# A change to a kernel

A Trainium2 kernel in Tile. Each change is traced through the code before it is run; then its result is given, and at the end why.

## The inputs

From the reference program:

~~~python
D_MODEL = 1024
BATCH = 1
SEQ = 256
DEPTH = 1
GRID_W = 64
N_MEM = 256
EPS = 1e-6
ATT_HEADS = 8
ATT_KV_HEADS = 2
ATT_HEAD_DIM = 64
ATT_WIDTH = ATT_HEADS * ATT_HEAD_DIM
KV_WIDTH = ATT_KV_HEADS * ATT_HEAD_DIM
ROPE_THETA = 10000.0
Q_BLOCK = 128
SGU_GROUPS = 4
SGU_WIDTH = 512
SGU_GROUP_CH = SGU_WIDTH // SGU_GROUPS
SGU_CHUNK = 128
IN_COLS = ATT_WIDTH + 2 * KV_WIDTH + 2 * SGU_WIDTH + 2 * D_MODEL
X_HEADS = 4
X_HEAD_DIM = 128
X_WIDTH = X_HEADS * X_HEAD_DIM
N_GROUPS = 4
EXPERTS_PER_GROUP = 4
N_EXPERTS = N_GROUPS * EXPERTS_PER_GROUP
TOP_K = 2
D_EXPERT = 512
DEPTH_2 = 2
N_MIXERS = 4
HEADS_PER_GROUP = 4
GROUP_WIDTH = D_MODEL // N_MIXERS
HD = GROUP_WIDTH // HEADS_PER_GROUP
MIX_WIDTH = N_MIXERS * GROUP_WIDTH
NSA_HEADS = HEADS_PER_GROUP
NSA_CMP_LEN = 32
NSA_CMP_STRIDE = 16
NSA_CMP_HIDDEN = 4 * HD
NSA_SEL_LEN = 64
NSA_TOPK = 16
NSA_WINDOW = 512
DIFF_HEADS = HEADS_PER_GROUP
DIFF_QK_DIM = HD // 2
DIFF_V_DIM = HD
GLA_HEADS = HEADS_PER_GROUP
HG_DK = HD
def setup_inputs(seed=0):
    out = dict(first_inputs(seed))
    for name, value in second_inputs(seed + 1).items():
        if name != "x":
            out[name + "_2"] = value
    return out
def setup_inputs(seed=0):
    import zlib
    import numpy as np
    out = dict(_drawn_inputs(seed))
    spreads = {}
    factors = {'nsa_qk_gain_2': 3.591,
     'diff_qk_gain_2': 3.562,
     'gla_norm_2': 2.947,
     'hgrn_norm_2': 3.634,
     'ple_norm_2': 19.249,
     'diff_lambda_2': 2.776,
     'diff_norm_2': 4.055}
    for name, (base, spread) in spreads.items():
        noise = np.random.default_rng([zlib.crc32(name.encode()), seed]).standard_normal(out[name].shape)
        drawn = base * np.exp(spread * noise) if base else spread * noise
        out[name] = __import__('jax').numpy.asarray(drawn.astype(out[name].dtype))
    for name, factor in factors.items():
        out[name] = (out[name] * factor).astype(out[name].dtype)
    return out
~~~

## The kernel

This version passes the check below. Parts that the changes do not touch are left out, as marked.

~~~python
import math
from contextlib import ExitStack, contextmanager
from functools import partial
from types import SimpleNamespace
import numpy as np
import concourse.bass as bass
import concourse.tile as tile
from concourse import mybir
from concourse._compat import with_exitstack
F32 = mybir.dt.float32
F32R = mybir.dt.float32r
BF16 = mybir.dt.bfloat16
# ... lines 13 to 19 left out
D = 1024
# ... lines 21 to 44 left out
        same = (r[:, None] // (2 * lv)) == (r[None, :] // (2 * lv))
# ... lines 46 to 93 left out
def _layout(i):
# ... lines 95 to 117 left out
    gu = np.stack([i["w_gate"][0], i["w_up"][0]], 1).reshape(16, 2, 2, 4, 128, 512)
# ... lines 119 to 146 left out
    gu = np.stack([i["moe_w_gate_2"][0], i["moe_w_up_2"][0]], 1).reshape(8, 2, 2, 4, 128, 7, 512)
# ... lines 148 to 161 left out
    def tile(self, shape, dt, name, tag=None, **k):
        return (self.first if (tag or name) in self.early else self.rest).tile(shape, dt, name=name, tag=tag or name, **k)
class _Prog:
    def __init__(self, ctx, tc, io, dump):
        self.tc, self.nc, self.io, self.dump_to = tc, tc.nc, io, dump
# ... lines 167 to 175 left out
        self.sp = None
        pairs = [pool(f"ps{n}", 2, space=PSUM) for n in range(3)]
        ones = [pool(f"ps{n}", 1, space=PSUM) for n in (3, 4)]
        self.psA = _Banks(pairs[0], pairs[1])
        self.psB = _Banks(pairs[2])
# ... lines 181 to 188 left out
        self.ss_n, self.gates = 0, []
        self.side = []
        self.late, self.last_split = [], None
        self.first_norm = False
        self.gcols = self.cp.tile([128, 10, 8], F32, name="gcols")
# ... lines 194 to 202 left out
    def phase(self, name, hl, raw=0, early=(), whole=False, **counts):
        self.counts = counts
        with ExitStack() as ctx:
            pool = lambda n, bufs: ctx.enter_context(self.tc.tile_pool(name=name + n, bufs=bufs))
            first, dead = self.raws, early and pool("_e", 2)
            if raw:
                self.raws = [pool("_r", raw)] * raw + first
            if whole:
                self.raws = self.raws + self.hls
            if hl:
                self.hl = self.hls + [pool("_w", hl)] * hl
            self.sp = _Tiles(early, dead, pool("", 2))
            self.turn_of = self.turn_hl = 0
            yield
            self.raws, self.hl = first, self.hls
        self.sp = None
# ... lines 219 to 224 left out
    def t8(self, name, dt=F32):
        return self.sp.tile([128, 2048], dt, name=name, tag="t8", bufs=self.counts["t8"])
# ... lines 227 to 229 left out
        return self.sp.tile(shape, dt, name=name, tag=tag, bufs=self.counts[tag])
    def bank(self, pool, name):
        return pool.take(name)
# ... lines 233 to 254 left out
    def load_ahead(self, *aps):
        for ap in aps:
            w = self.base.tile([128, 2048], F32, name="raw")
            self.nc.sync.dma_start(w[:, :ap.shape[1]], ap)
            self.ahead.append(w)
# ... lines 260 to 276 left out
        tiles = [self.split(w[:, i * n:(i + 1) * n]) for i in range(2)]
        self.run_late()
        def at(k, c0=0, c1=cols):
# ... lines 280 to 282 left out
    def later(self, chunks, do):
        self.late.append([chunks, do])
    def run_late(self, whole=False):
        due, self.late = self.late, []
        for n, do in due:
            if whole or n <= 1:
                for ins in do():
                    self.behind((ins,), (self.last_split[0 if ins.ins.engine == mybir.EngineType.Activation else 1],))
            else:
                self.late.append([n - 1, do])
    def behind(self, ins, last):
        for i, to in zip(ins, last):
            if not to:
                continue
            self.tc.add_manual_dep(i.ins, to.ins.name, mybir.DependencyInfo(
                mybir.DependencyClass.NoSync, mybir.DependencyReason.DATA), reason="issue order")
# ... lines 299 to 303 left out
    def warm(self, n):
        ps = self.bank(self.psC, "ps_w")
        for _ in range(n):
            ins = self.nc.tensor.matmul(ps, self.still, self.still[:, None, :].to_broadcast([128, 4, 128]), start=True, stop=True)
            self.behind((ins,), (self.mm_ins,))
# ... lines 309 to 314 left out
    def rsqrt(self, dst, src, mul, add, n, pool=False):
# ... lines 316 to 331 left out
    def squares(self, c, n, ts=(0, 1)):
        w = D // n
        for t in ts:
            ins = self.nc.scalar.activation(self.junk[:, :w], self.x[:, t, c * w:(c + 1) * w], AF.Square,
                                            accum_out=self.ss[:, t, c:c + 1])
        self.ss_n = n
        return ins
    def scaled(self, x, ss):
        rs = self.sp.tile([128, 2], F32, name="rs")
        self.rsqrt(rs, ss, 1.0 / D, EPS, 2)
        return self.scale_by(x, rs)
    def scale_by(self, x, rs):
        nc = self.nc
        xs = self.t8("xs").rearrange("p (t d) -> p t d", t=2)
        for c in range(2):
            sl = slice(c * 512, (c + 1) * 512)
# ... lines 348 to 357 left out
    def rms_x(self):
        return self.scaled(self.x, self.sum_x())
    def rstd_x(self):
        rs = self.sp.tile([128, 2], F32, name="rs")
        self.rsqrt(rs, self.sum_x(), 1.0 / D, EPS, 2)
        return rs
# ... lines 364 to 368 left out
    def split_evac(self, hi, lo, src, scale=None):
# ... lines 370 to 372 left out
        return (nc.scalar.activation(hi, src, AF.Identity, scale=scale),
                nc.vector.scalar_tensor_tensor(lo, src, scale, hi.bitcast(F32), op0=ALU.mult, op1=ALU.subtract))
    def transposed(self, xs, gain, pool=None, tag="t8"):
        nc = self.nc
        hi, lo = (self.tn(tag, "xt" + n, [128, 8, 256], F32R) for n in "hl")
        pool = pool or self.psA
        for k2 in range(4):
            ps = self.bank(pool, "ps_tr").rearrange("p (k t) -> p k t", k=2)
            for k in range(2):
                for t in range(2):
                    nc.tensor.transpose(ps[:, k, t * 128:(t + 1) * 128],
                                        xs[:, t, (2 * k2 + k) * 128:(2 * k2 + k + 1) * 128], self.ident)
            for k in range(2):
                kk = 2 * k2 + k
                ins = self.split_evac(hi[:, kk], lo[:, kk], ps[:, k], gain[:, kk:kk + 1])
        self.gates, self.tr_ins = [()] * 2 + [ins] * 8, ins
        return hi, lo
    def part_out(self, w, ps, xt, k0, n, g, first, last):
# ... lines 391 to 395 left out
        if last:
            xs = self.x[:, :, g * 256:(g + 1) * 256]
# ... lines 398 to 400 left out
        ps = self.bank(pool, name).rearrange("p (c t) -> p c t", c=2)
# ... lines 402 to 416 left out
        ps = self.turned(lambda c, t: pr[:, t, c * 128:(c + 1) * 128], "ps_p", self.psS)
# ... lines 418 to 420 left out
    def mixer1(self):
        nc, io = self.nc, self.io
# ... lines 423 to 501 left out
        def rotate():
            qk = v.qk
            ssq = self.sp.tile([128, 2, 10], F32, name="ssq")
            for t in range(2):
                sq = self.sp.tile([128, 10, 64], F32, name="sq", bufs=1)
# ... lines 507 to 512 left out
            for t in range(2):
                sq = self.sp.tile([128, 10, 64], F32, name="sq", bufs=1)
# ... lines 515 to 536 left out
        def head(h):
# ... lines 538 to 548 left out
            for k in range(2):
                for i, a in enumerate((v.p_t, p_t)):
                    sl = slice(64 * i, 64 * i + 64)
                    nc.tensor.matmul(o[sl], v.v[:, k, sl], a[:, k], start=k == 0, stop=k == 1)
            self.split_evac(v.ot[0][:, p], v.ot[1][:, p], o)
        def unit_mix(g2):
# ... lines 555 to 568 left out
            sl = slice(2 * g2, 2 * g2 + 2)
# ... lines 570 to 576 left out
        def merge(mm):
# ... lines 578 to 586 left out
            nc.vector.scalar_tensor_tensor(tmp, v.gates[g][:, m], 1.0, ps, op0=ALU.add, op1=ALU.mult)
            nc.vector.tensor_tensor(tmp[:, 0], tmp[:, 0], tmp[:, 1], op=ALU.add)
            nc.scalar.activation(v.mg[0][:, mm], tmp[:, 0], AF.Copy, scale=0.5)
            nc.vector.scalar_tensor_tensor(v.mg[1][:, mm], tmp[:, 0], 0.5, v.mg[0][:, mm].bitcast(F32),
                                           op0=ALU.mult, op1=ALU.subtract)
        def out(g, i):
            if i == 0:
# ... lines 594 to 596 left out
                v.out.append((w, self.bank(self.psA, "ps_r").rearrange("p (t c) -> p t c", t=2)))
            w, ps = v.out[g]
            self.part_out(self.split(w[:, i * 1024:(i + 1) * 1024]), ps, v.mg, 4 * i, 4, g, i == 0, i == 1)
        def cross_norm():
            self.warm(16)
            v.xt = self.transposed(self.rms_x(), self.gcols[:, 1])
        def cross_q(g):
# ... lines 604 to 606 left out
            nc.scalar.mul(v.q_t[:, 2 * g:2 * g + 2], cols_of(v.xt, io["w_cq"][g], "ps_cq"), 128 ** -0.5)
# ... lines 608 to 616 left out
        def cross_out(i):
            if i == 0:
                v.wc = [self.load(io["w_co"][g].rearrange("p k c -> p (k c)")) for g in range(2)]
                v.pc = [[self.bank(self.psA, "ps_co") for t in range(2)] for g in range(2)]
            for g in range(2):
                w = self.split(v.wc[g][:, i * 1024:(i + 1) * 1024])
                for t in range(2):
# ... lines 624 to 626 left out
                    if i == 1:
                        xs = self.x[:, t, g * 512:(g + 1) * 512]
                        nc.vector.tensor_tensor(xs, xs, v.pc[g][t], op=ALU.add)
                        self.squares(g, 2, (t,))
        steps = dict(mn=mem_norm, xn=norm, ln=unit_norm, tb=tables, ro=rotate, tq=turn_qk, cn=cross_norm)
# ... lines 632 to 642 left out
    def load_consts(self):
        nc, io = self.nc, self.io
        o, w = _COFF["ident"]
        nc.sync.dma_start(self.ident, io["consts"][:, o:o + w])
        nc.sync.dma_start(self.gcols, io["gcols"].rearrange("p (n k) -> p n k", k=8))
    def load_x(self):
        nc, io = self.nc, self.io
# ... lines 650 to 655 left out
    def logits(self, gain, wr, n, xt):
        nc = self.nc
        xt = xt.rearrange("p (k t) -> p k t", k=8)
        lg = self.bank(self.psB, "ps_lg")[:, :2 * n].rearrange("p (t n) -> p t n", t=2)
        for k2 in range(4):
            ps = self.turned(lambda c, t: self.x[:, t, (2 * k2 + c) * 128:(2 * k2 + c + 1) * 128], "ps_tr", self.psA)
            self.xt_ins = (
                nc.scalar.activation(xt[:, 2 * k2], ps[:, 0], AF.Identity, scale=gain[:, 2 * k2:2 * k2 + 1]),
                nc.vector.tensor_scalar(xt[:, 2 * k2 + 1], ps[:, 1], gain[:, 2 * k2 + 1:2 * k2 + 2], None, op0=ALU.mult))
            for k in (2 * k2, 2 * k2 + 1):
                for t in range(2):
                    nc.tensor.matmul(lg[:, t], xt[:, k, t * 128:(t + 1) * 128], wr[:, k], start=k + t == 0, stop=k + t == 8)
# ... lines 668 to 670 left out
    def fill(self, n=1):
        for _ in range(n):
            if self.side:
                self.side.pop(0)()
# ... lines 675 to 707 left out
        ps = self.bank(self.psC, "ps_rk")[:, :2 * n].rearrange("p (t n) -> p t n", t=2)
        before = self.c("before").bitcast(BF16)
# ... lines 710 to 715 left out
    def split_rows(self, rs):
        nc = self.nc
        h = self.sp.tile([128, 2, D], F32R, name="xsh", bufs=1)
        l = self.sp.tile([128, 2, D], F32R, name="xsl", bufs=1)
        for t in range(2):
            for c in range(2):
                sl = slice(c * 512, (c + 1) * 512)
                hi = nc.scalar.activation(h[:, t, sl], self.x[:, t, sl], AF.Copy, scale=rs[:, t:t + 1])
                if t + c == 0:
                    self.behind((hi,), self.xt_ins)
        def low(t, c, last=None):
            sl = slice(c * 512, (c + 1) * 512)
            ins = nc.vector.scalar_tensor_tensor(l[:, t, sl], self.x[:, t, sl], rs[:, t:t + 1], h[:, t, sl].bitcast(F32),
                                                 op0=ALU.mult, op1=ALU.subtract)
            self.behind((ins,), (last,))
            return ins
        return (h, l), low, hi
    def gate_splits(self, rows, low, ev):
        self.last_ev = ev[7]
        self.gates = [(rows, low), (rows, ev[0][1]), (rows, ev[2][1]), (ev[1][0], ev[4][1]), (ev[4][0], ev[6][1]), ev[7]]
    def tokens_of(self, mask, n):
        ps = self.bank(self.psC, "ps_ct")[:, :n]
        for t in range(2):
            self.nc.tensor.matmul(ps, self.c("before").bitcast(BF16)[:, 128:], mask[:, t], start=t == 0, stop=t == 1)
        return ps
    def overflow_flag(self, cnt, rows):
        nc = self.nc
        m = self.small("cnt", 1)
        nc.vector.tensor_reduce(m, cnt, axis=AX.X, op=ALU.max)
# ... lines 745 to 751 stand in the diff
        some = nc.values_load(flag[0:1, 0:1])
        raws, self.raws, ahead, self.ahead = self.raws, [r for r in self.raws if r not in (self.base, self.hls[0])], self.ahead, []
        with tc.If(some > 0):
            idr = self.sp.tile([128, 128], F32R, name="idr", bufs=1)
            nc.vector.tensor_copy(idr, self.ident)
            xt = self.t8("xo").rearrange("p (k t) -> p k t", k=8)
            for k in range(8):
                ps = self.bank(self.psC, "ps_xo")[:, :256]
                for t in range(2):
                    for h in range(2):
                        nc.tensor.matmul(ps[:, t * 128:(t + 1) * 128], parts[h][:, t, k * 128:(k + 1) * 128], idr,
                                         start=h == 0, stop=h == 1)
                nc.scalar.activation(xt[:, k], ps, AF.Identity, scale=gain[:, k:k + 1])
# ... lines 765 to 767 left out
            with tc.For_i(0, n, 1) as e:
                oc = self.sp.tile([128, 2], F32, name="oc")
                nc.sync.dma_start(oc, ov[bass.ds(e, 1)].rearrange("o p t -> (o p) t"))
                y = [self.bank(self.psA, "ps_oy") for _ in range(4)]
                for f in range(nf):
                    acc = []
                    for a, pool in ((0, self.psB), (1, self.psC)):
                        self.turn_of = 0
                        w = [self.load(gu(e, f, a, c)).rearrange("p (k c) -> p k c", k=4) for c in range(2)]
                        pss = [self.bank(pool, "ps_og").rearrange("p (m t) -> p m t", m=2) for _ in range(2)]
                        for m in range(4):
                            for k in range(8):
                                nc.tensor.matmul(pss[m // 2][:, m % 2], w[k // 4][:, k % 4, m * 128:(m + 1) * 128], xt[:, k],
                                                 start=k == 0, stop=k == 7)
                        acc.append(pss)
                    ht = self.t8("hto")[:, :1024].rearrange("p (k t) -> p k t", k=4)
                    for m in range(2):
                        sl = slice(2 * m, 2 * m + 2)
                        nc.scalar.activation(ht[:, sl], acc[0][m], AF.Silu)
                        nc.vector.tensor_tensor(ht[:, sl], ht[:, sl], acc[1][m], op=ALU.mult)
                    for c in range(2):
                        w = self.load(down(e, f, c))
                        for q, k, h, r in self.down_parts(w, nf, c):
                            for t in range(2):
                                nc.tensor.matmul(y[2 * t + h], ht[:, k, t * 128:(t + 1) * 128], r,
                                                 start=f == 0 and k == 0, stop=f == nf - 1 and k == 3)
                for t in range(2):
# ... lines 795 to 801 stand in the diff
        for q in range(4):
            part = w[:, q * 512:(q + 1) * 512]
            yield (q, q, c, part) if nf == 1 else (q, 2 * c + q // 2, q % 2, part)
    def moe1(self):
        nc, io = self.nc, self.io
        gain = self.gcols[:, 3]
        rs = self.rstd_x()
        self.once = [self.t8("x_t")]
        ps = self.logits(gain, self.w_r[0], 20, self.once[0])
        lg = self.small("lg", 2, 20)
        for t in range(2):
            nc.vector.scalar_tensor_tensor(lg[:, t], ps[:, t], rs[:, t:t + 1], self.b_r, op0=ALU.mult, op1=ALU.add)
        parts, low, rows = self.split_rows(rs)
# ... lines 815 to 822 left out
        for t in range(2):
            ins = nc.vector.scalar_tensor_tensor(groups(mask)[:, t], r[:, t, 1:], 1.5, selb[:, t], op0=ALU.is_lt, op1=ALU.mult)
# ... lines 825 to 833 left out
        comb = self.small("comb", 2, 16)
        nc.vector.tensor_tensor(groups(comb), w4[:, :, None, :].to_broadcast(sh), groups(mask), op=ALU.mult)
        self.dump("comb", comb)
        y = [self.bank(self.psA, "ps_y") for _ in range(4)]
        st = {}
        def places(g):
            oh = self.sp.tile([128, 2, 4, 64], F32R, name="oh")
            for t in range(2):
                nc.vector.tensor_tensor(oh[:, t], self.c("slots")[:, None, :64].to_broadcast([128, 4, 64]),
                                        rk[:, t, 4 * g:4 * g + 4, None].to_broadcast([128, 4, 64]), op=ALU.is_equal)
            st["oh", g] = oh
            st["xe", g] = self.t8("xe").rearrange("p (k e s) -> p k e s", k=8, e=4)
        def gather(g, k):
            oh, xe = st["oh", g], st["xe", g]
            ps = self.bank(self.psC if g else self.psG, "ps_ga")[:, :256].rearrange("p (e s) -> p e s", e=4)
            for n, (t, h) in enumerate((t, h) for t in range(2) for h in range(2)):
                nc.tensor.matmul(ps, parts[h][:, t, k * 128:(k + 1) * 128], oh[:, t], start=n == 0, stop=n == 3)
            if k % 2:
                nc.vector.tensor_scalar(xe[:, k], ps, gain[:, k:k + 1], None, op0=ALU.mult)
            else:
                nc.scalar.activation(xe[:, k], ps, AF.Identity, scale=gain[:, k:k + 1])
        def turn(j):
            oh = st["oh", j // 2][:, :, 2 * (j % 2):2 * (j % 2) + 2].rearrange("p t e s -> p t (e s)").bitcast(F32)
            ps = self.bank(self.psC, "ps_oh")
            for t in range(2):
                nc.tensor.transpose(ps[:, t * 128:(t + 1) * 128], oh[:, t], self.ident)
            for t in range(2):
                nc.tensor.matmul(ps[:, 256:258], oh[:, t], comb[:, t, 2 * j:2 * j + 2], start=t == 0, stop=t == 1)
            oht = self.sp.tile([128, 256], F32R, name="oht", bufs=3)
            cw = self.sp.tile([128, 1], F32, name="cw", bufs=3)
            nc.scalar.copy(oht, ps[:, :256])
            for b in range(2):
                r = slice(64 * b, 64 * b + 64)
                nc.scalar.copy(cw[r], ps[r, 256 + b:257 + b])
            st["oht", j] = oht, cw
        def products(ps, xs, aps, first=True, last=True):
            ws = [self.load_halves(ap) for ap in aps]
            for k in range(4):
                for b in range(2):
                    nc.tensor.matmul(ps[64 * b:64 * b + 64], xs(k, b), ws[b][k // 2][:, k % 2 * 512:(k % 2 + 1) * 512],
                                     start=first and k == 0, stop=last and k == 3)
        def up(j, a):
            xe = st["xe", j // 2]
            ps = self.bank(self.psB, "ps_gu")
            for c in range(2):
                products(ps, lambda k, b: xe[:, 4 * c + k, 2 * (j % 2) + b], [io["w_gu1"][2 * j + b, a, c] for b in range(2)],
                         c == 0, c == 1)
                self.fill(2)
# ... lines 882 to 886 left out
        def hidden(j):
# ... lines 888 to 891 left out
            nc.scalar.copy(ht.rearrange("p f s -> p (f s)"), pt)
            st["ht", j] = ht
        def down(j):
            ht = st["ht", j]
            for c in range(2):
                ps = self.bank(self.psC, "ps_d")
                products(ps, lambda k, b: ht[:, k, 64 * b:64 * b + 64], [io["w_d1"][2 * j + b, c] for b in range(2)])
                o = [self.sp.tile([128, 512], F32R, name="oe" + n) for n in "hl"]
# ... lines 900 to 911 left out
        flag = self.overflow_flag(self.tokens_of(mask, 16), 64)
        def second(j):
            up(j, 1)
            self.side.append(partial(turn, j))
            if j == 7:
                self.fill(99)
            if j < 6 and j % 2 == 0:
                places(j // 2 + 1)
                self.side += [partial(gather, j // 2 + 1, k) for k in range(8)]
        def first(j):
            if j % 2 == 0:
                self.fill(99)
            up(j, 0)
        parts_of = {"u": first, "v": second, "h": hidden, "d": down, "s": scatter}
# ... lines 926 to 929 left out
        for t in range(2):
            for c in range(2):
                xs = self.x[:, t, c * 512:(c + 1) * 512]
                nc.vector.tensor_tensor(xs, xs, y[2 * t + c], op=ALU.add)
                self.squares(c, 2, (t,))
        w = io["w_in2_0"].rearrange("g p k c -> g p (k c)")
        self.load_ahead(io["g_final"].broadcast_to([128, D]), w[3], w[4], w[5])
        self.overflow(flag, parts, gain, comb, (rk, 64 - 1000.5), 16, 1,
                      lambda e, f, a, c: io["w_gu1"][bass.ds(e, 1), a, c].rearrange("o p k c -> (o p) (k c)"),
                      lambda e, f, c: io["w_d1"][bass.ds(e, 1), c].rearrange("o p k c -> (o p) (k c)"))
        self.dump("x3", self.x)
    def norm2(self, l, gain):
        nc = self.nc
        if not self.first_norm:
            self.warm(16)
            return self.transposed(self.rms_x(), gain)
        self.first_norm, x = False, self.x
        self.warm(16)
        g = self.load(self.io["g_final"].broadcast_to([128, D]), D)
        ss = self.sum_x()
        rs, rq = (self.sp.tile([128, 2], F32, name="rs") for _ in range(2))
        self.rsqrt(rs, ss, 1.0 / D, EPS, 2)
        for c in range(2):
            for t in range(2):
                sl = slice(c * 512, (c + 1) * 512)
                nc.vector.tensor_tensor(x[:, t, sl], x[:, t, sl], g[:, sl], op=ALU.mult)
                nc.scalar.activation(self.junk[:, :512], x[:, t, sl], AF.Square, accum_out=self.ss[:, t, c:c + 1])
        su = self.sp.tile([128, 2], F32, name="ss")
        nc.vector.tensor_reduce(su, self.ss[:, :, :2], axis=AX.X, op=ALU.add)
        nc.vector.tensor_tensor(rq, rs, rs, op=ALU.mult)
        nc.vector.tensor_tensor(su, su, rq, op=ALU.mult)
        self.rsqrt(rq, su, 1.0 / D, EPS, 2)
        nc.vector.tensor_tensor(rq, rq, rs, op=ALU.mult)
        xs = self.scale_by(x, rq)
        xt = self.transposed(xs, gain)
        for c in range(2):
            for t in range(2):
                sl = slice(c * 512, (c + 1) * 512)
                nc.gpsimd.tensor_scalar(x[:, t, sl], x[:, t, sl], rs[:, t:t + 1], None, op0=ALU.mult)
        return xt
    def head_rstd(self, name, x, d, pool=True):
# ... lines 971 to 973 left out
        for t in range(2):
            sq = self.sp.tile([128, 512], F32, name="hsq", tag="pr", bufs=3)
# ... lines 976 to 980 left out
    def mixer2(self, l):
        nc, io = self.nc, self.io
# ... lines 983 to 995 left out
        xt = self.norm2(l, self.gcols[:, 4 + 3 * l])
# ... lines 997 to 1089 left out
        def gates():
# ... lines 1091 to 1191 left out
        def to_mix(c2):
# ... lines 1193 to 1200 left out
            sl = slice(2 * c2, 2 * c2 + 2)
            self.split_evac(v.mix[0][:, sl], v.mix[1][:, sl], ps)
        def out(g, m):
# ... lines 1204 to 1207 left out
            w, bank, parts, n = v.out[g]
# ... lines 1209 to 1227 left out
    def linear_attention(self, qt, kt, b):
        nc = self.nc
        at = self.sp.tile([128, 8, 3, 128], F32, name="at", tag="at", bufs=1)
        zs, xk = [], []
        for _ in range(2):
# ... lines 1233 to 1240 left out
        def fill_z(z, e, lv, first=False):
            sl = slice(0, lv) if first else slice(lv, 2 * lv)
# ... lines 1243 to 1325 left out
    def compressed(self, l, k2, pos, cw2, gc, q_t, ng, out):
        nc, io = self.nc, self.io
        ps = self.bank(self.psD, "ps_ch").rearrange("p (j c) -> p j c", j=2)
# ... lines 1329 to 1341 left out
        nc.scalar.copy(hid, ps)
        hv = self.sp.tile([128, 2, 4, 32], F32, name="hv", bufs=1)
        self.zero(hv)
        yield
        ps = self.bank(self.psD, "ps_cht")[:, :128].rearrange("p (j c n) -> p j c n", j=2, c=2)
# ... lines 1347 to 1350 left out
        th = self.sp.tile([128, 2, 2, 15], F32, name="hth", bufs=1)
        nc.scalar.activation(th, ps[:, :, :, :15], AF.Tanh, scale=0.5)
        nc.vector.scalar_tensor_tensor(hk, th[:, 0], 1.0, ps[:, 0, :, :15], op0=ALU.add, op1=ALU.mult)
        for c in range(2):
            sh = [128, 4, 15]
            nc.vector.scalar_tensor_tensor(hv[:, c, :, :15], th[:, 1, c, None].to_broadcast(sh), 1.0,
                                           ps[:, 1, c, None, :15].to_broadcast(sh), op0=ALU.add, op1=ALU.mult)
        ps = self.bank(self.psD, "ps_cc")
# ... lines 1359 to 1364 left out
        for h in range(4):
            nc.scalar.copy(vc[32 * h:32 * h + 32, h], ps[32 * h:32 * h + 32, 64:128])
# ... lines 1367 to 1374 left out
        yield
        ps = self.bank(self.psD, "ps_kct")
        nc.tensor.transpose(ps[:, :15], kc.rearrange("p a d -> p (a d)"), self.ident[:15, :15])
        for a in range(2):
            r = slice(64 * a, 64 * a + 64)
            nc.scalar.activation(kct[r, a, :15], ps[r, :15], AF.Identity, scale=gc[r, 3:4])
# ... lines 1381 to 1383 left out
        ps = self.bank(self.psD, "ps_cs")[:, :128].rearrange("p (t h n) -> p t h n", t=2, h=4)
# ... lines 1385 to 1401 left out
        yield
        ps = self.bank(self.psD, "ps_pc")
# ... lines 1404 to 1406 left out
        nc.scalar.copy(pct, ps[:, :256])
        ps = self.bank(self.psD, "ps_co").rearrange("p (c t) -> p c t", c=2)
        for c in range(2):
            nc.tensor.matmul(ps[:, c], vc[:, 2 * c:2 * c + 2].rearrange("p h d -> p (h d)"), pct, start=True, stop=True)
        nc.vector.tensor_tensor(out, out, ps, op=ALU.add)
        yield
# ... lines 1413 to 1420 left out
    def sparse_head(self, q_t, k_t, ng, h):
# ... lines 1422 to 1444 left out
        for br in range(2):
# ... lines 1446 to 1448 left out
            nc.scalar.copy(pts[:, br], ps[:, :3])
        return pts
    def diff_head(self, l, q_t, k_t, lam):
# ... lines 1452 to 1457 left out
        self.behind((nc.vector.tensor_tensor(lm, l4[:, :, 0], l4[:, :, 1], op=ALU.mult),), self.tr_ins[1:])
# ... lines 1459 to 1462 left out
        def head(h):
# ... lines 1464 to 1466 left out
            for c in range(2):
# ... lines 1468 to 1476 left out
                for t in range(2):
                    sl = slice(t * 128, t * 128 + 128 * (t + 1))
                    m = mx[:, 2 * c + t:2 * c + t + 1]
                    nc.vector.tensor_reduce(m, sc[:, sl], axis=AX.X, op=ALU.max, negate=True)
                    nc.scalar.activation(pr[:, sl], sc[:, sl], AF.Exp, bias=m, accum_out=sm[:, 2 * c + t:2 * c + t + 1])
# ... lines 1482 to 1484 left out
            pts = self.sp.tile([128, 2, 3, 128], F32, name="dpt", tag="pt", bufs=3)
            for c in range(2):
                p = prs[c]
                nc.scalar.mul(p[:, :128], p[:, :128], sm[:, 2 * c:2 * c + 1])
                nc.vector.tensor_scalar(p[:, 128:], p[:, 128:], sm[:, 2 * c + 1:2 * c + 2], None, op0=ALU.mult)
                ps = self.bank(self.psS, "ps_dp").rearrange("p (n t) -> p n t", n=4)
                for n in range(3):
                    nc.tensor.transpose(ps[:, n], p[:, n * 128:(n + 1) * 128], self.ident)
# ... lines 1493 to 1527 stand in the diff
                self.squares(g, 4)
            else:
                nc.sync.dma_start(self.out[:, :, sl], self.x[:, :, sl])
        self.dump(f"h{l}c", self.x)
# ... lines 1532 to 1538 stand in the diff
            wg = self.weights(io["w_fg"][j], 8)
            wu = self.weights(io["w_fu"][j], 8)
            hh = self.sp.tile([128, 2, 256], F32R, name="ffh")
            hl = self.sp.tile([128, 2, 256], F32R, name="ffl")
            for m in range(2):
                ps = self.bank(self.psB, "ps_fg").rearrange("p (a t) -> p a t", a=2)
                self.proj_t(ps[:, 0], wg, m, xt, 8)
                self.proj_t(ps[:, 1], wu, m, xt, 8)
                sg = self.sp.tile([128, 256], F32, name="ffs")
                nc.scalar.activation(sg, ps[:, 0], AF.Silu)
                nc.vector.tensor_tensor(sg, sg, ps[:, 1], op=ALU.mult)
                nc.scalar.copy(hh[:, m], sg)
# ... lines 1551 to 1565 stand in the diff
        nc, io = self.nc, self.io
        gain = self.gcols[:, 8]
        rs = self.rstd_x()
        self.once = [self.t8("once"), self.t8("x_t")]
        ps = self.logits(gain, self.w_r[1], 8, self.once[1])
        lg = self.small("lg", 2, 8)
        nc.vector.tensor_tensor(lg, ps, rs[:, :, None].to_broadcast([128, 2, 8]), op=ALU.mult)
        parts, low, rows = self.split_rows(rs)
# ... lines 1574 to 1576 left out
        st = {}
# ... lines 1578 to 1587 left out
        last = nc.vector.tensor_copy(idx, wide)
        def in_order(name, a):
            o = self.small(name, 2, 8)
            for t in range(2):
                ins = nc.vector.tensor_tensor(tmp[:, t], hot, a[:, t, None, :].to_broadcast(sh), op=ALU.mult)
                self.behind((ins,), (last,))
# ... lines 1594 to 1596 left out
        low(1, 0, last)
        rk_o = in_order("rk_o", rk)
        def weigh():
            st["comb"] = comb = self.top2(lg, 8, mask)
            st["comb_o"] = in_order("comb_o", comb)
            nc.vector.tensor_scalar(wide, pos, 4.5, 64.0, op0=ALU.is_lt, op1=ALU.mult)
            past = self.small("past", 2, 8)
            nc.vector.tensor_tensor(past, rk, wide[:, None, :].to_broadcast([128, 2, 8]), op=ALU.subtract)
            nc.vector.tensor_tensor(wide, cnt, wide, op=ALU.subtract)
            st["past"] = past
            st["flag"] = self.overflow_flag(wide, 64)
        _, expert = nc.values_load_multi_w_load_instructions(idx[0:1, :], engines=(mybir.EngineType.SP,), min_val=0, max_val=7)
        def of(name, p, *i):
            return io[name][(bass.ds(expert[p], 1), *i)].rearrange("o p k c -> (o p) k c")
        groups = dict(a=(0, 2, 128), n=(5, 3, 64), b=(2, 2, 128), c=(4, 1, 128))
        def places(g):
            p, n, w = groups[g]
            oh = self.sp.tile([128, 2, n, w], F32R, name="oh", tag="oh", bufs=1)
            ins = nc.vector.tensor_tensor(oh, self.c("slots")[:, None, None, :w].to_broadcast([128, 2, n, w]),
                                          rk_o[:, :, p:p + n, None].to_broadcast([128, 2, n, w]), op=ALU.is_equal)
            st["oh", g] = oh
            if g == "n":
                st["xn"] = self.sp.tile([128, 8, 3, 64], F32, name="xn", bufs=1)
                return ins
            for i in range(n):
                xe = self.t8("xe", F32R)
                st["xe", p + i] = [xe[:, h * 1024:(h + 1) * 1024].rearrange("p (k s) -> p k s", k=8) for h in range(2)]
            return ins
        def gather(g, k):
            p, n, w = groups[g]
            oh = st["oh", g].rearrange("p t e s -> p t (e s)")
            first = g in "an"
            ps = self.bank(self.psG if first else self.psC, "ps_ga")[:, :n * w]
            for i, (t, h) in enumerate((t, h) for t in range(2) for h in range(2)):
                ins = nc.tensor.matmul(ps, parts[h][:, t, k * 128:(k + 1) * 128], oh[:, t], start=i == 0, stop=i == 3)
                if not first:
                    self.behind((ins,), (self.mm_ins,))
            def empty():
                if g == "n":
                    return nc.scalar.activation(st["xn"][:, k].rearrange("p e s -> p (e s)"), ps, AF.Identity, scale=gain[:, k:k + 1]),
                ins = ()
                for i in range(n):
                    xe = st["xe", p + i]
                    ins += self.split_evac(xe[0][:, k], xe[1][:, k], ps[:, i * 128:(i + 1) * 128], gain[:, k:k + 1])
                return ins
            if first:
                return empty()
            self.later(1, empty)
        def turn(p):
            n = 1 if p < 5 else 2
            oh = self.sp.tile([128, 2, n, 128 // n], F32, name="oh1", bufs=1)
            w = 128 // n
            nc.vector.tensor_tensor(oh, self.c("slots")[:, None, None, :w].to_broadcast([128, 2, n, w]),
                                    rk_o[:, :, p, None, None].to_broadcast([128, 2, n, w]), op=ALU.is_equal)
            ps = self.bank(self.psC, "ps_oh")
            for t in range(2):
                nc.tensor.transpose(ps[:, t * 128:(t + 1) * 128], oh[:, t].rearrange("p n s -> p (n s)"), self.ident)
            if n == 1:
                st["oht", p] = oht = self.sp.tile([128, 256], F32R, name="oht", bufs=1)
                nc.scalar.copy(oht, ps[:, :256])
                return
            for b in range(2):
                r = slice(64 * b, 64 * b + 64)
                nc.scalar.copy(ohn[r, b], ps[r, :256])
        def products(out, xs, ws, first, last):
            for k, (x, w) in enumerate(zip(xs, ws)):
                for b in range(2):
                    ins = nc.tensor.matmul(out[64 * b:64 * b + 64], x, w[b], start=first and k == 0, stop=last and k + 1 == len(xs))
                    self.behind((ins,), (self.mm_ins,))
                    self.mm_ins = ins
        def narrow(m):
            both = range(2)
            if m > 0:
# ... lines 1670 to 1672 left out
                for c in both:
                    w = self.load(of("w_d2", 5 + j, f, c).rearrange("p k c -> p (k c)"))
# ... lines 1675 to 1679 left out
            if m < 21:
                j, f = divmod(m, 7)
                if f == 2:
                    self.side.append(partial(turn, 5 + j))
                ps = self.bank(self.psD, "ps_gn")
                for c in both:
                    w = [self.load(of("w_gu2", 5 + j, f, a, c).rearrange("p k c -> p (k c)")) for a in both]
                    products(ps, [st["xn"][:, 4 * c + k, j] for k in range(4)],
                             [[w[b][:, k * 512:(k + 1) * 512] for b in both] for k in range(4)], c == 0, c == 1)
                hn = self.sp.tile([128, 512], F32, name="hn", bufs=1)
                self.later(ahead, lambda: (nc.scalar.copy(hn, ps),))
                turns.append(partial(turn_hn, hn))
        def turn_hn(hn):
            ps = turned(hn).rearrange("p (k b s) -> p k b s", k=4, b=2)
            htn = st["htn"] = self.sp.tile([128, 4, 64], F32, name="htn", bufs=1)
            self.later(ahead - 1, lambda: (nc.scalar.activation(htn, ps[:, :, 0], AF.Silu),
                                           nc.vector.tensor_tensor(htn, htn, ps[:, :, 1], op=ALU.mult)))
        def turned(h):
            ps = self.bank(self.psC, "ps_ht")
            for k in range(4):
                ins = nc.tensor.transpose(ps[:, k * 128:(k + 1) * 128], h[:, k * 128:(k + 1) * 128], self.ident)
                self.behind((ins,), (self.mm_ins,))
            return ps
        def up(n):
# ... lines 1704 to 1706 left out
            for a in range(2):
                for c in range(2):
# ... lines 1709 to 1717 left out
                    else:
                        self.fill()
                if a == 0:
                    self.later(ahead - 1, lambda ps=ps: (nc.scalar.activation(h, ps, AF.Silu),))
                else:
                    self.later(ahead - 1, lambda ps=ps: (nc.vector.tensor_tensor(h, h, ps, op=ALU.mult),))
            st["h", n] = h
        def turn_h(n):
# ... lines 1726 to 1729 left out
            self.later(ahead - 1, lambda: self.split_evac(*(t.rearrange("p k s -> p (k s)") for t in ht), ps))
            st["ht", n] = ht
        def down(n):
            p, f = divmod(n, 7)
            if f == 0:
                st["yd", p] = [self.bank(self.psB, "ps_yd") for _ in range(2)]
            yd, ht = st["yd", p], st["ht", n]
            for c in range(2):
                w = self.weights(of("w_d2", p, f, c), 2)
# ... lines 1739 to 1742 left out
                if c == 0:
                    self.fill()
            if f == 6:
                finish(p, yd)
        def finish(p, yd):
            st["o", p] = []
            def empty(y):
                o = [self.sp.tile([128, 512], F32R, name="oe" + i, tag="oe", bufs=3) for i in "hl"]
                st["o", p].append(o)
                return self.split_evac(o[0], o[1], y)
            for c, y in enumerate(yd):
                self.later(1 + c, partial(empty, y))
            self.side += [partial(scatter, p, c, t) for c in range(2) for t in range(2)]
        def scatter(p, c, t):
            ps = self.bank(self.psC, "ps_sc")
            if len(st["o", p]) <= (c if p < 5 else 0):
                self.run_late(True)
            oht, o = (st["oht", p], st["o", p][c]) if p < 5 else (ohn[:, c], st["o", p][0])
            for i in range(2):
                ins = nc.tensor.matmul(ps, oht[:, t * 128:(t + 1) * 128], o[i], start=i == 0, stop=i == 1)
                self.behind((ins,), (self.mm_ins,))
# ... lines 1764 to 1773 stand in the diff
        ev = [gather("a", k) for k in range(8)]
        places("n")
        evn = [gather("n", k) for k in range(8)]
        self.gates = [(evn[7][0], ev[7][3])]
        ohn = self.sp.tile([128, 2, 256], F32R, name="ohn", bufs=1)
        nc.gpsimd.memset(ohn.bitcast(F32), 0.0)
        at = {(1, 2): "b", (3, 2): "c"}
        for n in range(36):
            if n < 35:
# ... lines 1783 to 1785 left out
                if f == 4:
                    self.side.append(partial(turn, p))
                if (p, f) in at:
                    self.fill(99)
                    g = at[p, f]
                    places(g)
                    self.side += [partial(gather, g, k) for k in range(8)]
                up(n)
            else:
# ... lines 1795 to 1814 stand in the diff
    p.out = out
    def block1():
        with p.phase("mix1", 1, **MIX1):
            p.mixer1()
        with p.phase("moe1", 0, raw=6, whole=True, t8=3):
            p.moe1()
    def layer0():
        with p.phase("mix2_0", 0, **MIX2):
            p.first_norm = not start
            p.mixer2(0)
        with p.phase("ffn", 4, t8=3):
            p.ple(0, p.ffn())
    def layer1():
# ... lines 1828 to 1836 stand in the diff
    for f in (block1, layer0, layer1):
        if not start or f.__name__ == start:
            f()
    if start and start != "layer1":
        p.nc.sync.dma_start(out, p.x)
def kernel(**inputs):
    import concourse.bacc as _bacc
    import concourse.tile as _tile
    from concourse.bass_utils import run_bass_kernel_spmd as _run
    nc = _bacc.Bacc("TRN2", target_bir_lowering=False, num_devices=1)
    arrays, io = {}, {}
    for name, a in _layout({k: np.asarray(v) for k, v in inputs.items()}).items():
        arrays[f"in_{name}"] = a
        io[name] = nc.dram_tensor(f"in_{name}", a.shape, mybir.dt.from_np(a.dtype), kind="ExternalInput").ap()
    out = nc.dram_tensor("out_0", (128, 2, D), F32, kind="ExternalOutput").ap()
# ... lines 1852 to 1854 left out
    return r.results[0]["out_0"].transpose(1, 0, 2).reshape(1, S, D)
~~~

## The check

Each version is built for the chip and then run in the instruction-level simulator with its race detector on. The run must end, and the outputs must be finite and agree with the reference within bounds. A version can fail by a data race, a semaphore race, a deadlock, NaN or inf, wrong values, a read of memory that it has not written, or a refusal by the build. The simulator fills memory that was never written with NaN and refuses most reads of bytes that still belong to an earlier tile. Tile gives a tile its slot at its first write; tiles of one tag take their slots in the order in which the code first writes them, while other ready work may be reordered; a deadlock over slots is found when the kernel is built.

## Change 1, to the kernel above

~~~diff
--- before.py
+++ after.py
@@ -745,7 +745,7 @@
         f = self.sp.tile([128, 1], I32, name="flag", bufs=1)
         nc.vector.tensor_scalar(f, m, rows + 0.5, None, op0=ALU.is_gt)
         return f
-    def overflow(self, flag, parts, gain, comb, past, n, nf, gu, down):
+    def overflow(self, flag, parts, gain, comb, past, n, nf, gu, down, squares=True):
         nc, tc = self.nc, self.tc
         over = self.small("over", 2, n)
         nc.vector.scalar_tensor_tensor(over, past[0], past[1], comb, op0=ALU.is_gt, op1=ALU.mult)
@@ -795,7 +795,7 @@
                     for c in range(2):
                         xo = self.x[:, t, c * 512:(c + 1) * 512]
                         nc.vector.scalar_tensor_tensor(xo, y[2 * t + c], oc[:, t:t + 1], xo, op0=ALU.mult, op1=ALU.add)
-            for c in range(2):
+            for c in range(2 * squares):
                 self.squares(c, 2)
         self.raws, self.ahead = raws, ahead
     def down_parts(self, w, nf, c):
@@ -1493,35 +1493,37 @@
                 nc.scalar.copy(pts[:, c], ps[:, :3])
             return pts
         return head
-    def ple_rows(self, l):
+    def ple_rows(self, l, pp, pool):
         nc, io = self.nc, self.io
         p = self.load(io[f"p_t_{l}"].rearrange("p k t -> p (k t)"), 512)
         p = [a.rearrange("p (k t) -> p k t", k=2) for a in self.split(p[:, :512])]
-        pp = self.sp.tile([128, 2, D], F32, name="pp", bufs=1)
         w = self.weights(io[f"w_pp_{l}"], 2)
         for t in range(2):
             for c in range(2):
-                ps = self.bank(self.psB, "ps_pp")
+                ps = self.bank(pool, "ps_pp")
                 for k in range(2):
                     self.mm3(ps, [a[:, k, t * 128:(t + 1) * 128] for a in p],
                              w(k, c * 512, (c + 1) * 512), k == 0, k == 1)
                 nc.scalar.copy(pp[:, t, c * 512:(c + 1) * 512], ps)
-        return pp
-    def ple(self, l, pp=None):
+            yield
+    def ple(self, l, pp):
         nc, io = self.nc, self.io
         if l == 0:
-            self.warm(16)
-        xs = self.rms_x()
-        pp = pp or self.ple_rows(l)
-        xt = self.transposed(xs, self.gcols[:, 6 + 3 * l])
+            self.warm(6)
+        xt = self.transposed(self.x, self.gcols[:, 6 + 3 * l])
+        for c in range(2):
+            self.behind((self.squares(c, 2),), self.tr_ins)
+        rs = self.rstd_x()
+        nc.vector.tensor_scalar(rs, rs, 0.5, None, op0=ALU.mult)
         for g in range(4):
             w = self.weights(io[f"w_ple_{l}"][g], 8)
             ps = self.bank(self.psA, "ps_pl").rearrange("p (t c) -> p t c", t=2)
             for t in range(2):
                 self.proj(ps[:, t], w, xt, t, 8)
             sl = slice(g * 256, (g + 1) * 256)
-            th = self.sp.tile([128, 2, 256], F32, name="ple_th")
-            nc.scalar.activation(th, ps, AF.Tanh, scale=0.5)
+            th = self.sp.tile([128, 2, 256], F32, name="ple_th", tag="oe" if l else "ple_th", bufs=3 if l else 2)
+            for t in range(2):
+                nc.scalar.activation(th[:, t], ps[:, t], AF.Tanh, scale=rs[:, t:t + 1])
             nc.vector.scalar_tensor_tensor(th, th, 1.0, pp[:, :, sl], op0=ALU.add, op1=ALU.mult)
             nc.vector.scalar_tensor_tensor(self.x[:, :, sl], th, 0.5, self.x[:, :, sl], op0=ALU.mult, op1=ALU.add)
             if l == 0:
@@ -1532,7 +1534,9 @@
     def ffn(self):
         nc, io = self.nc, self.io
         xs = self.rms_x()
-        pp = self.ple_rows(0)
+        pp = self.sp.tile([128, 2, D], F32, name="pp", bufs=1)
+        for _ in self.ple_rows(0, pp, self.psB):
+            pass
         xt = self.transposed(xs, self.gcols[:, 5])
         y = [self.bank(self.psA, "ps_fy") for _ in range(4)]
         for j in range(14):
@@ -1551,15 +1555,14 @@
                 nc.vector.tensor_tensor(hl[:, m], sg, hh[:, m].bitcast(F32), op=ALU.subtract)
             wd = self.weights(io["w_fd"][j], 2)
             for k in range(2):
-                for t in range(2):
-                    for c in range(2):
+                for c in range(2):
+                    for t in range(2):
                         self.mm3(y[2 * t + c], [a[:, k, t * 128:(t + 1) * 128] for a in (hh, hl)],
                                  wd(k, c * 512, (c + 1) * 512), j + k == 0, j == 13 and k == 1)
-        for t in range(2):
-            for c in range(2):
+        for c in range(2):
+            for t in range(2):
                 xs = self.x[:, t, c * 512:(c + 1) * 512]
                 nc.vector.tensor_tensor(xs, xs, y[2 * t + c], op=ALU.add)
-                self.squares(c, 2, (t,))
         self.dump("h0b", self.x)
         return pp
     def moe2(self):
@@ -1764,10 +1767,7 @@
                 self.mm_ins = ins
             xo = self.x[:, t, c * 512:(c + 1) * 512]
             empty = lambda: (nc.vector.scalar_tensor_tensor(xo, ps, st["comb_o"][:, t, p:p + 1], xo, op0=ALU.mult, op1=ALU.add),)
-            if p == 4:
-                st["last"] = *empty(), self.squares(c, 2, (t,))
-            else:
-                self.later(1, empty)
+            self.later(1, empty)
         turns, ahead = [], len(self.hl) // 2
         steps = {int(1 + 1.55 * m): m for m in range(22)}
         low(1, 1, places("a"))
@@ -1795,20 +1795,24 @@
                 self.run_late(True)
                 turn_h(n - 1)
                 self.run_late(True)
+                pp = self.t8("pp").rearrange("p (t c) -> p t c", t=2)
+                more = self.ple_rows(1, pp, self.psA)
+                next(more)
             if n > 0:
                 down(n - 1)
             if n in steps:
                 narrow(steps[n])
         self.run_late(True)
-        self.fill(99)
-        add, sq = st["last"]
-        self.gates = [(), (sq, add), (sq, add)]
-        flat = lambda a: a.rearrange("p k c -> p (k c)")
-        self.load_ahead(flat(io["p_t_1"]), flat(io["w_pp_1"]), flat(io["w_ple_1"][0]), flat(io["w_ple_1"][1]))
+        next(more)
+        while self.side or self.late:
+            self.fill()
+            self.run_late(True)
+        self.load_ahead(*(io["w_ple_1"][g].rearrange("p k c -> p (k c)") for g in range(4)))
         self.overflow(st["flag"], parts, gain, st["comb"], (st["past"], 64 - 1000.5), 8, 7,
                       lambda e, f, a, c: io["w_gu2"][bass.ds(e, 1), f, a, c].rearrange("o p k c -> (o p) (k c)"),
-                      lambda e, f, c: io["w_d2"][bass.ds(e, 1), f, c].rearrange("o p k c -> (o p) (k c)"))
+                      lambda e, f, c: io["w_d2"][bass.ds(e, 1), f, c].rearrange("o p k c -> (o p) (k c)"), False)
         self.dump("h1b", self.x)
+        return pp
 @with_exitstack
 def tile_two_blocks(ctx, tc, io, out, dump=None, start=None):
     p = _Prog(ctx, tc, io, dump)
@@ -1828,9 +1832,7 @@
         with p.phase("mix2_1", 0, **MIX2):
             p.mixer2(1)
         with p.phase("moe2", 2, raw=4, t8=4):
-            p.moe2()
-        with p.phase("ple1", 2, t8=3):
-            p.ple(1)
+            p.ple(1, p.moe2())
     if start and start != "block1":
         p.load_consts()
         p.load_x()
~~~

### Trace

1. Hunks in order.
- `overflow`: new argument `squares`; the closing `self.squares(c, 2)` loop runs `2 * squares` times (`junk`, `ss`).
- `ple_rows`: now a generator; `pp` and the PSUM pool are passed in; it yields after each `t`.
- `ple`: `warm(6)`; transposes `self.x` directly; squares and `rstd_x` come afterwards; `rs` halved; `th` takes tag `oe`, bufs 3, for l=1; Tanh per `t` with a pointer scale.
- `ffn`: allocates `pp`, drains `ple_rows` on psB; swaps c/t order in the down matmuls and adds; drops the squares.
- `moe2` scatter: p == 4 is deferred like the rest; its squares go.
- `moe2` tail: `pp` from tag `t8`, `ple_rows(1, pp, psA)` in two `next` calls; drain loop; gates removed; `load_ahead` of four `w_ple_1` chunks; `squares=False`; returns `pp`.
- `layer1`: `ple(1)` runs inside phase `moe2`; phase `ple1` is removed.

2. Arithmetic of `ple`. Old: tanh(0.5 · ((x·rs·g)W)). New: `transposed(self.x, gain)` gives x·g, the projection gives `ps[:, t]` of shape [128, 256], and `scale=rs[:, t:t + 1]` holds 0.5·rstd. Is the partition of `ps[:, t]` the token? The later line adds `th` into `self.x[:, :, sl]` with the same [128, 2, 256] shape, so it is, and `rs` is [128, 2] per token. The products are equal. A per-partition scale pointer with a PSUM input is legal on ScalarE, as the Trainium skill's "ScalarE: Activation LUTs" describes. `self.x` is indexed `[:, t, cols]` in `logits` just as `xs` is in `transposed`, with fp32 input to an fp32 bank.

3. Who writes `ss` before `rstd_x`? `squares(c, 2)` for c=0,1 and t=0,1 writes `ss[:, t, 0:2]` and sets `ss_n = 2`, then `sum_x` follows. The body of `sum_x` is left out. The squares removed from `ffn`, `scatter` and the second `overflow` fed only the old `rms_x` in `ple`, which is gone. `moe1` calls `overflow` without the argument, so `2 * True` = 2 trips remain for `norm2`. `ple(0)` still ends in `squares(g, 4)` for mixer2(1). The `behind` call zips a one-element tuple with `tr_ins`, tying the last square to the ScalarE half of the final evacuation, an earlier instruction on the same engine; the edge points backward and forms no cycle.

4. Hazards on `x` in `ple`. Transposes and squares read all of `x`; trip g=0 writes columns 0:256, trip g=3 columns 768:1024. Each write needs `th`, which needs `rs` (all four squares) and `ps` (all of `xt`, hence all 16 transposes). The reads are complete by data dependence. The x updates inside `tc.If` precede the transposes, as the block is scheduled as one unit.

5. Generator count. `ffn` exhausts it. In `moe2` the `else` branch runs only at n=35: the first `next` loads, splits, does t=0 and yields; the second does t=1 and yields. No third call exists, so no StopIteration, and all four [t, c] quarters of `pp` are written.

6. Do the split weights survive between the two `next` calls? Between them stands `down(34)` (p=4, f=6) with two `self.weights` chunks. `steps` ends at int(1+1.55·21) = 33, so no `narrow` at n=35. If `split` uses one tile pair per call: p takes one, `w_pp` two, `down` four. The t=1 matmuls are written after the `down(34)` matmuls and still read p and w. A deadlock needs those seven to exceed the ring; `hl` here is `self.hls` plus two `_w` slots, and the bodies of `split`, `weights` and the size of `hls` are left out. Tiles are separate objects, and without fixed TensorE order the t=1 matmuls depend only on p, `w_pp` and psA, so they can run early and free the slots. Only `behind` edges inside `mm3` could bind them; lines 299 to 303 are left out. The suspicion stays open as a possible D.

7. Tag `t8`, 4 slots. At n=35 `up(34)` is done, so the `xe` tiles have no readers left. `pp` takes one slot and lives to the end of `ple`. `self.once` was given `once` and `x_t`; lines 234 to 254 and 765 to 767 are left out. Inside the If, `xo` and `hto` take two: pp + xo + hto = 3. In `ple`, `transposed` takes hi and lo: pp + 2 = 3. `rstd_x` replaces `rms_x`, so no `xs` tile is needed. Three of four fit, with one spare for a live `once`. `tn` passes `bufs=self.counts["t8"]`, 4 as elsewhere, and [128, 8, 256] f32r is 8192 bytes, the tag's size.

8. psA has four banks (two pools of 2). At n=35 `yd` sits in psB and scatter in psC; `ps_pp` takes four psA banks, each copied out at once by ScalarE. `mm3` starts at k=0 and stops at k=1 per bank. The If then takes four for `y` after those are released. In `ffn`, `y[2 * t + c]` are four separate banks, so the swapped order leaves each group's start (j+k=0) and stop (j=13, k=1) intact; the Trainium skill's "PSUM — Partial Sum Buffer" confines a start's clearing to its own bank.

9. Drain loop. After `down(34)`, `finish(4)` queues two `empty` calls and four scatters; `run_late(True)` runs the empties. Each trip pops one scatter, which queues its add, and `run_late(True)` issues it. After four trips both lists are empty, so every add into `x` is written before `overflow`. `run_late` ties each to `last_split`, earlier instructions.

10. Tag `oe`. `th` is [128, 2, 256] f32 = 2048 bytes, equal to `oe` [128, 512] f32r, bufs 3 in both. Earlier `oe` tiles are released after the scatters; trips g=0..2 take three slots, g=3 reuses one after its x update. For l=0, tag `ple_th` bufs 2 matches the pool.

11. `load_ahead`. Four tiles as before, now `w_ple_1[0..3]`, consumed by four `weights` calls in order g=0..3. `ahead` is stashed across the If and restored. `p_t_1` and `w_pp_1` load earlier, while `ahead` holds nothing from this call. Old phase `ple1` reset `turn_of` and `hl`; `ple` now uses moe2's rings, equal in `hl` (2). The removed gates were issue-order edges only, and `transposed` sets its own.

12. Space. No new tag in moe2 except that `rs` is reused; `pp` of phase `ple1` is gone. `ffn` keeps `pp` in the same pool.

13. Weighing. Values agree by step 2, and every moved read has a printed writer. The riskiest new access is the t=1 pass of `ple_rows` reading p and w after `down(34)`; `next(more)` writes it against live tiles, so Tile holds those slots until it is done. What remains is a possible slot deadlock on the split ring or on `t8` around the If, resting on unprinted lines. The printed lines show none; the forecast is a pass.

Verdict before the run: it passes the check (chance of passing: 66 in 100).

### Result

The version deadlocked.

~~~text
DeadlockException: Deadlock detected!
Tile xo_17719 (needed by I-17716, BassTileConditionalBlock from kernel.py::754) is waiting for a slot of tag 't8' of pool 'moe2' (bufs=4); only 1 of that tag's slots is held (by pp_17582), but this control-flow block can't start until as many are free as its body uses.
If the tiles on a line above must be live at the same time, raise bufs= for their tag or give some of them another tag.
  line 1854, in kernel: with _tile.TileContext(nc, schedule_with_timeline_sim=True) as tc:
~~~

## Trying a fix

The message names `xo_17719`, needed by the conditional block at kernel line 754. Tag `t8` of pool `moe2` has bufs=4, and `pp_17582` holds one. The block waits for all slots its body uses at once. With nf=7 the unrolled `for f in range(nf)` writes seven `hto` tiles beside `xo`: eight allocations on four slots, so likely all four are required. Counting only live tiles gives too few. The line `pp = self.t8("pp")` set it off, since `pp` is read in `ple`, after the block. `pp` therefore needs 8192 bytes outside every tag the block uses. Tags `xn` (6144) and `oh` (2048) supply exactly that, and their last readers precede n=35. Each slot added to `t8` would cost 8192 bytes more. `moe1` holds no `t8` tile across its block, so it needs no mending.

~~~diff
--- before.py
+++ after.py
@@ -1505,5 +1505,6 @@
                     self.mm3(ps, [a[:, k, t * 128:(t + 1) * 128] for a in p],
                              w(k, c * 512, (c + 1) * 512), k == 0, k == 1)
-                nc.scalar.copy(pp[:, t, c * 512:(c + 1) * 512], ps)
+                for i in range(2):
+                    nc.scalar.copy(pp[2 * c + i][:, t], ps[:, i * 256:(i + 1) * 256])
             yield
     def ple(self, l, pp):
@@ -1525,5 +1526,5 @@
             for t in range(2):
                 nc.scalar.activation(th[:, t], ps[:, t], AF.Tanh, scale=rs[:, t:t + 1])
-            nc.vector.scalar_tensor_tensor(th, th, 1.0, pp[:, :, sl], op0=ALU.add, op1=ALU.mult)
+            nc.vector.scalar_tensor_tensor(th, th, 1.0, pp[g], op0=ALU.add, op1=ALU.mult)
             nc.vector.scalar_tensor_tensor(self.x[:, :, sl], th, 0.5, self.x[:, :, sl], op0=ALU.mult, op1=ALU.add)
             if l == 0:
@@ -1536,4 +1537,5 @@
         xs = self.rms_x()
         pp = self.sp.tile([128, 2, D], F32, name="pp", bufs=1)
+        pp = [pp[:, :, g * 256:(g + 1) * 256] for g in range(4)]
         for _ in self.ple_rows(0, pp, self.psB):
             pass
@@ -1796,5 +1798,7 @@
                 turn_h(n - 1)
                 self.run_late(True)
-                pp = self.t8("pp").rearrange("p (t c) -> p t c", t=2)
+                pa = self.sp.tile([128, 2, 768], F32, name="ppa", tag="xn", bufs=1)
+                pb = self.sp.tile([128, 2, 256], F32, name="ppb", tag="oh", bufs=1)
+                pp = [pa[:, :, i * 256:(i + 1) * 256] for i in range(3)] + [pb]
                 more = self.ple_rows(1, pp, self.psA)
                 next(more)
~~~

No `t8` tile now lives across the block, so all four slots can be free. The two tiles fill `xn` and `oh` exactly, so the space total stays. The last read of `xn` is written at n=32, and the gathers from `oh` feed `up` for p=4, which ends at n=34. The eight views cover the same columns in both layers. Still open are the split ring around `down(34)` and a second deadlock that the first one hid; a pass is likelier. Chance of passing: 75 in 100.

The patched version passed the check.

The run confirms that freeing `t8` across the block removes the deadlock; the patched version was not run on a chip. That the block needs all four slots follows from the message: one of four was held, and the three left were not enough. That the repeated `hto` line raises the need to four stays an inference, since lines 765 to 767 of the body are left out. The patch cures the fault and keeps the whole change. It gives up single 512-column copies: each bank is emptied by two ScalarE copies, in `ffn` too, and `pp` now waits for the last readers of `xn` and `oh`.

## Why change 1 failed

The deciding rule comes from the message: a conditional block needs its slots free before it starts, so a tile released only after the block counts against it. Here `pp`'s last reader needs `transposed(self.x, ...)`, which follows the block's updates of `x`, so each waits for the other. In the original kernel the same body was safe, because `pp` was made later, in phase `ple1`, under its own tag.

On a chip. The build stops while the instructions are being ordered, so no program exists and nothing reaches a chip.

The trace in hindsight. Step 7 went wrong at "Inside the If, `xo` and `hto` take two: pp + xo + hto = 3" and "Three of four fit". It counted `hto` by name, once, and assumed that the peak of live tiles decides, as if a conditional block took its slots tile by tile. Neither was checked.

The call `self.overflow(..., 8, 7, ...)` unrolls the `hto` line seven times, against nf = 1 in `moe1`. A tag asked for more tiles than it has slots, with a new holder released only after the block, should have kept the step from concluding that they fit.

Step 13 named `t8` around the If but called the risk "resting on unprinted lines". The `xo` and `hto` allocations, the loop count and the lifetime of `pp` are all printed. Its next words, "The printed lines show none", passed over them.

Step 6's possible deadlock on the split ring is not a fault here: the patched version keeps `down(n - 1)` between the two `next(more)` calls and builds.

To carry over. When a change makes a tile live across a `tc.If` or another control-flow block, check whether the body allocates under the same tag, and count those allocations with the Python loops unrolled at the call's real arguments. If they exceed the slots left free and the tile's release depends on the block, expect a slot deadlock at build.
